# A change to a kernel

A Trainium2 kernel in Tile. Each change is traced through the code before it is run; then its result is given, and at the end why.

## The inputs

From the reference program:

~~~python
D_MODEL = 1024
BATCH = 1
SEQ = 256
DEPTH = 2
HEAD_DIM = 64
N_HEADS_A = D_MODEL // (2 * HEAD_DIM)
N_HEADS_B = D_MODEL // (2 * HEAD_DIM)
N_KV_B = N_HEADS_B // 4
N_HEADS_C = D_MODEL // HEAD_DIM
WINDOW_B = 128
DILATION_PAIRS = ((128, 1), (512, 4), (2048, 16))
BLOCK = 128
D_FF = 4 * D_MODEL
EPS = 1e-6
EVEN_IN_WIDTH = 3 * N_HEADS_A * HEAD_DIM + N_HEADS_B * HEAD_DIM + 2 * N_KV_B * HEAD_DIM
EVEN_MIX_WIDTH = (N_HEADS_A + N_HEADS_B) * HEAD_DIM
ODD_IN_WIDTH = 3 * N_HEADS_C * HEAD_DIM + N_HEADS_C
ODD_MIX_WIDTH = N_HEADS_C * HEAD_DIM
N_MIXERS = 2
N_ML_LAYERS = (DEPTH + 1) // 2
N_NSA_LAYERS = DEPTH // 2
RMS_EPS = 1e-6
LN_EPS = 1e-6
NEG_INF = -1e30
ML_INNER = 2 * D_MODEL
ML_HEADS = 4
ML_DH = ML_INNER // ML_HEADS
ML_CONV = 4
ML_QKV_BLK = 4
ML_NBLK = ML_INNER // ML_QKV_BLK
ML_CHUNK = 64
NSA_HEADS = 16
NSA_GROUPS = 4
NSA_HPG = NSA_HEADS // NSA_GROUPS
NSA_DK = 64
NSA_DV = 64
NSA_INNER = NSA_HEADS * NSA_DV
ROPE_DIM = NSA_DK // 4
CMP_BLOCK = 32
def setup_inputs(seed=0):
    out = dict(first_inputs(seed))
    for name, value in second_inputs(seed + 1).items():
        if name != "x":
            out[name + "_2"] = value
    return out
def setup_inputs(seed=0):
    import zlib
    import numpy as np
    out = dict(_drawn_inputs(seed))
    spreads = {}
    factors = {'g_mix': 3.781,
     'a_q_gain': 8.0,
     'a_k_gain': 8.0,
     'b_q_gain': 8.0,
     'b_k_gain': 8.0,
     'c_q_gain': 8.0,
     'c_k_gain': 8.0,
     'ml_norm_2': 3.593,
     'ml_conv_b_2': 3.734,
     'ml_ln_w_2': 8.0,
     'ml_skip_2': 8.0,
     'nsa_norm_2': 8.0,
     'nsa_b_gate_2': 29.739,
     'nsa_cmp_pe_2': 8.0,
     'final_norm_2': 25.84,
     'b_sinks': 38.913}
    for name, (base, spread) in spreads.items():
        noise = np.random.default_rng([zlib.crc32(name.encode()), seed]).standard_normal(out[name].shape)
        drawn = base * np.exp(spread * noise) if base else spread * noise
        out[name] = __import__('jax').numpy.asarray(drawn.astype(out[name].dtype))
    for name, factor in factors.items():
        out[name] = (out[name] * factor).astype(out[name].dtype)
    return out
~~~

## The kernel

This version passes the check below. Parts that the changes do not touch are left out, as marked.

~~~python
import numpy as np
import concourse.bass as bass
import concourse.tile as tile
from concourse import mybir
F32 = mybir.dt.float32
F32R = mybir.dt.float32r
I32 = mybir.dt.int32
AF = mybir.ActivationFunctionType
ALU = mybir.AluOpType
AX = mybir.AxisListType
P = 128
T = 256
KT = 8
EPS = 1e-6
BIG = 1e30
L0_A = 8
L0_IN = 9
L0_OUT = 4
L1_IN = 12
L1_OUT = 4
MLP_CH = 16
ML_IN = 16
ML_OUT = 8
class Cols:
    def __init__(self, **widths):
        self.at, n = {}, 0
        for k, w in widths.items():
            self.at[k] = (n, w)
            n += w
        self.n = n
    def __call__(self, t, k):
        o, w = self.at[k]
        return t[:, o:o + w]
    def fill(self, arrays):
        out = np.zeros((P, self.n), np.float32)
        for k, a in arrays.items():
            o, w = self.at[k]
            a = np.asarray(a, np.float32).reshape(a.shape[0], -1)
            assert a.shape[1] == w, (k, a.shape, w)
            out[:a.shape[0], o:o + w] = a
        return out
VEC = Cols(g=56, hg=6, sink=8, bf=1, cw=64, cb=16, lnw=16, skip=16, bif=8, bg=48, pe=32)
CST = Cols(ident=128, causal=256, mlmask=256, gmask=32, vmask=32, cc=32, ss=32, cmp=30, any=2,
           sel=16, cnt=1)
MLW = Cols(wq=64, wk=64, wv=64, wqr=256, wif=1536)
class Builder:
    def __init__(self, tc, aps):
        self.tc, self.nc, self.d = tc, tc.nc, aps
        self.chunk_no = 0
    def raw_chunk(self):
        w = self.ring.tile([P, 2048], F32, name="wraw", tag="wraw", bufs=3)
        self.nc.sync.dma_start(out=w, in_=self.d["w"][self.chunk_no])
        self.chunk_no += 1
        return w
    def chunk(self):
        nc = self.nc
        w = self.raw_chunk()
        hi = self.ring.tile([P, 2048], F32R, name="whi", tag="whi", bufs=3)
        lo = self.ring.tile([P, 2048], F32R, name="wlo", tag="wlo", bufs=3)
        for s in (slice(0, 1024), slice(1024, 2048)):
            nc.scalar.activation(hi[:, s], w[:, s], AF.Copy)
            nc.vector.tensor_tensor(lo[:, s], w[:, s], hi[:, s].bitcast(F32), op=ALU.subtract)
        return hi, lo
    def split(self, hi, lo, src):
        self.nc.scalar.activation(hi, src, AF.Copy)
        self.nc.vector.tensor_tensor(lo, src, hi.bitcast(F32), op=ALU.subtract)
    def gemm_tok(self, n=512):
        nc = self.nc
        ps = [self.pg.tile([P, 512], F32, name="g", tag="g") for _ in range(2)]
# ... lines 70 to 82 left out
    def gemm_small(self, hi, lo, n):
        nc = self.nc
        ps = self.pg.tile([P, 512], F32, name="g", tag="g")
# ... lines 86 to 96 left out
    def bank(self):
        return {"ps": self.pg.tile([P, 2, T], F32, name="g", tag="g"), "new": True}
    def bank_add(self, bank, w, blk, acts, last):
        nc = self.nc
        hi, lo = w
        for i, (ah, al) in enumerate(acts):
            for j in range(2):
                s = slice((blk + 2 * i + j) * P, (blk + 2 * i + j + 1) * P)
                o = bank["ps"][:, j]
                nc.tensor.matmul(o, hi[:, s], ah, start=bank["new"], stop=False)
                bank["new"] = False
                nc.tensor.matmul(o, hi[:, s], al, start=False, stop=False)
                nc.tensor.matmul(o, lo[:, s], ah, start=False, stop=last and j == 1 and i == len(acts) - 1)
    def gemm_feat(self):
        b = self.bank()
        self.bank_add(b, self.chunk(), 0, [(self.xh[:, k], self.xl[:, k]) for k in range(KT)], True)
        return b["ps"]
    def rsqrt(self, y, v):
        nc = self.nc
        n = v.shape[-1]
        t = self.small.tile([P, n], F32, name="rs_t", tag=f"rs_t{n}", bufs=2)
        nc.vector.tensor_scalar(t.bitcast(I32), v.bitcast(I32), 1, None, op0=ALU.logical_shift_right)
        nc.vector.tensor_scalar(y.bitcast(I32), t.bitcast(I32), -1.0, float(0x5F3759DF),
                                op0=ALU.mult, op1=ALU.add)
        for c in (3.0, 12.0, 768.0):
            nc.vector.tensor_tensor(t, y, y, op=ALU.mult)
            nc.vector.tensor_tensor(t, t, v, op=ALU.mult)
            nc.vector.scalar_tensor_tensor(y, t, c, y, op0=ALU.subtract, op1=ALU.mult)
        nc.vector.tensor_scalar(y, y, -1.0 / 8192.0, None, op0=ALU.mult)
    def norm_tile(self, kt, gi):
# ... lines 127 to 133 left out
        if kt == 0:
            self.acc = self.small.tile([P, T], F32, name="acc", tag="acc", bufs=1)
            nc.scalar.activation(self.acc, x, AF.Square)
        else:
            sq = self.small.tile([P, T], F32, name="sq", tag="sq", bufs=2)
            nc.scalar.activation(sq, x, AF.Square)
            nc.vector.tensor_tensor(self.acc, self.acc, sq, op=ALU.add)
    def norm_end(self, kind):
        nc = self.nc
        ps = self.pa.tile([P, 512], F32, name="a", tag="a")
        for b in range(2):
            nc.tensor.matmul(ps[:, b:b + 1], self.acc[:, b * P:(b + 1) * P], self.ones, start=True, stop=True)
        v = self.small.tile([P, 2], F32, name="nv", tag="nv", bufs=2)
        r = self.small.tile([P, 2], F32, name="nr", tag="nr", bufs=2)
        nc.vector.tensor_scalar(v, ps[:, :2], 1.0 / 1024.0, EPS, op0=ALU.mult, op1=ALU.add)
        if kind == "rsqrt":
            self.rsqrt(r, v)
        else:
            nc.vector.reciprocal(r, v)
        self.rstd = r
    def rstd_row(self, scale=1.0):
        nc = self.nc
        ps = self.pa.tile([P, 512], F32, name="a", tag="a")
        for b in range(2):
            nc.tensor.matmul(ps[:, b * P:(b + 1) * P], self.rstd[:, b:b + 1].to_broadcast([P, P]),
                             self.ident, start=True, stop=True)
        row = self.small.tile([P, T], F32, name="row", tag="row", bufs=2)
        nc.scalar.activation(row, ps[:, :T], AF.Copy, scale=scale)
        return row
    def residual(self, n0, ps, gi, row=None):
        nc = self.nc
        x = self.xT[:, n0:n0 + 2]
        if row is not None:
            t = self.small.tile([P, 2, T], F32, name="res", tag="res", bufs=1)
            nc.vector.tensor_tensor(t, ps, row.unsqueeze(1).to_broadcast([P, 2, T]), op=ALU.mult)
            ps = t
        nc.vector.tensor_tensor(x, ps, x, op=ALU.add)
        for kt in (n0, n0 + 1):
            self.norm_tile(kt, gi)
    def out_proj(self):
        banks = [self.bank() for _ in range(4)]
        def add(acts, last, gi=None):
            for q in range(2):
                w = self.chunk()
                for i in range(2):
                    n = 2 * q + i
                    self.bank_add(banks[n], w, 8 * i, acts, last)
                    if last:
                        self.residual(2 * n, banks[n]["ps"], gi)
        return add
    def mlp(self, gi_next):
        nc, tc = self.nc, self.tc
        with tc.tile_pool(name="mlp", bufs=2) as pool:
            hh = pool.tile([P, 32, T], F32R, name="hh", tag="hh", bufs=1)
            hl = pool.tile([P, 32, T], F32R, name="hl", tag="hl", bufs=1)
            for n in range(16):
                ps = self.gemm_feat()
                r = pool.tile([P, 2, T], F32, name="relu", tag="relu")
                s = pool.tile([P, 2, T], F32, name="rsq", tag="rsq")
# ... lines 193 to 203 left out
    def tok_evac(self, pool, ps, tag, sq=None, width=512, bufs=1):
        nc = self.nc
        t = pool.tile([P, 2, width], F32, name=tag, tag=tag, bufs=bufs)
        for b in range(2):
            nc.scalar.activation(t[:, b], ps[b], AF.Copy, scale=self.rstd[:, b:b + 1])
            if sq is not None:
                ss, nh = sq
                s = pool.tile([P, width], F32, name="hsq", tag="hsq", bufs=2)
                nc.scalar.activation(s[:, :nh * 64], ps[b][:, :nh * 64], AF.Square, scale=self.rstd[:, b:b + 1])
                nc.vector.tensor_reduce(ss[:, b], s[:, :nh * 64].rearrange("p (h d) -> p h d", d=64),
                                        axis=AX.X, op=ALU.add)
        return t
    def head_norm(self, pool, ss, tiles):
        nc = self.nc
        n = ss.shape[1] * ss.shape[2]
        v = pool.tile([P, n], F32, name="hv", tag=f"hv{n}", bufs=1)
        r = pool.tile([P, 2, n // 2], F32, name="hr", tag=f"hr{n}", bufs=1)
# ... lines 221 to 229 left out
    def to_feat(self, dst, t, c0, scale=None):
        nc = self.nc
        ps = self.pa.tile([P, 512], F32, name="a", tag="a")
        for b in range(2):
            nc.tensor.transpose(ps[:, b * P:(b + 1) * P], t[:, b, c0:c0 + P], self.ident)
        if scale is None:
            nc.scalar.activation(dst, ps[:, :T], AF.Copy)
        else:
            nc.scalar.activation(dst, ps[:, :T], AF.Copy, scale=scale)
    def softmax(self, pool, s, table, e0, e1, gate=None, nsink=None, sink=None):
        nc = self.nc
        L = pool.tile([P, 384], F32, name="L", tag="L", bufs=3)
        nm = pool.tile([P, 2], F32, name="nm", tag="nm", bufs=4)
        den = pool.tile([P, 2], F32, name="den", tag="den", bufs=4)
        blocks = ((0, slice(0, 128), slice(128, 256)), (1, slice(128, 384), slice(0, 256)))
        for b, c, tb in blocks:
            nc.vector.tensor_tensor_reduce(L[:, c], s[:, c], table[:, tb], op0=ALU.add, op1=ALU.min, scale=-1.0,
                                           scalar=BIG if nsink is None else nsink, accum_out=nm[:, b:b + 1])
        for b, c, tb in blocks:
            nc.scalar.activation(L[:, c], L[:, c], AF.Exp, bias=nm[:, b:b + 1], scale=-1.0,
                                 accum_out=den[:, b:b + 1])
        if sink is not None:
            es = pool.tile([P, 2], F32, name="es", tag="es", bufs=4)
            nc.scalar.activation(es, nm, AF.Exp, bias=sink, scale=1.0)
            nc.vector.tensor_tensor(den, den, es, op=ALU.add)
        inv = pool.tile([P, 2], F32, name="inv", tag="inv", bufs=4)
        nc.vector.reciprocal(inv, den)
        if gate is not None:
            nc.vector.tensor_tensor(inv, inv, gate, op=ALU.mult)
        for b, c, tb in blocks:
            nc.vector.tensor_scalar(L[:, c], L[:, c], inv[:, b:b + 1], None, op0=ALU.mult)
        return L
    def weights_T(self, pool, L):
        nc = self.nc
        ps = self.pa.tile([P, 512], F32, name="a", tag="a")
        for i in range(3):
            nc.tensor.transpose(ps[:, i * P:(i + 1) * P], L[:, i * P:(i + 1) * P], self.ident)
        pt = pool.tile([P, 384], F32, name="pt", tag="pt", bufs=3)
        nc.scalar.activation(pt, ps[:, :384], AF.Copy)
        return pt
    def scores(self, q, k, e0, extra=None):
        nc = self.nc
        s = self.pa.tile([P, 512], F32, name="a", tag="a")
        for c, t0, w in ((0, 0, P), (P, P, 2 * P)):
            nc.tensor.matmul(s[:, c:c + w], q[e0:e0 + 64, t0:t0 + P], k[e0:e0 + 64, :w],
                             start=True, stop=extra is None)
            if extra is not None:
                sel, rows = extra
                nc.tensor.matmul(s[:, c:c + w], sel, rows[:, :w], start=False, stop=True)
        return s
    def pv(self, o, e0, pt, v, c0, start, stop):
        nc = self.nc
        nc.tensor.matmul(o[e0:e0 + 64, :T], v[:, 0, c0:c0 + 64], pt[:, :T], start=start, stop=False)
        nc.tensor.matmul(o[e0:e0 + 64, P:T], v[:, 1, c0:c0 + 64], pt[:, T:], start=False, stop=stop)
    def causal_heads(self, pool, qT, kT, kidx, v, vcol, tables, yh, yl, npair, extra=None, sinks=None):
        for p in range(npair):
            o = self.pa.tile([P, 512], F32, name="a", tag="a")
            for e in range(2):
                h = 2 * p + e
                s = self.scores(qT[:, p], kT[:, kidx(p)], 64 * e, extra(h) if extra else None)
                kw = {}
                if sinks is not None:
                    kw = dict(nsink=sinks[0][:, h:h + 1], sink=sinks[1][:, h:h + 1])
                L = self.softmax(pool, s, tables(h), 0, 0, **kw)
                pt = self.weights_T(pool, L)
                self.pv(o, 64 * e, pt, v, vcol(p, e), True, True)
            self.split(yh[:, p], yl[:, p], o[:, :T])
    def layer0(self):
        nc, tc = self.nc, self.tc
        hg = VEC(self.vec, "hg")
        with tc.tile_pool(name="l0", bufs=2) as pool:
            tabs = pool.tile([P, 16, T], F32, name="tabs", tag="tabs", bufs=1)
            for i in range(2):
                nc.gpsimd.dma_start(out=tabs[:, 8 * i:8 * i + 8], in_=self.d["tabs"][:, 8 * i:8 * i + 8])
            gk = pool.tile([P, 2], F32, name="gk", tag="gk", bufs=1)
# ... lines 305 to 307 left out
            nsink = pool.tile([P, 8], F32, name="nsink", tag="nsink", bufs=1)
            sink = VEC(self.vec, "sink")
            nc.vector.tensor_scalar(nsink, sink, -1.0, None, op0=ALU.mult)
            qT = pool.tile([P, 8, T], F32, name="qT", tag="qT", bufs=1)
            kT = pool.tile([P, 5, T], F32, name="kT", tag="kT", bufs=1)
            yh = pool.tile([P, 8, T], F32R, name="yh", tag="yh", bufs=1)
            yl = pool.tile([P, 8, T], F32R, name="yl", tag="yl", bufs=1)
            ss = pool.tile([P, 2, 16], F32, name="ssA", tag="ssA", bufs=1)
            sb = pool.tile([P, 2, 10], F32, name="ssB", tag="ssB", bufs=1)
# ... lines 317 to 338 left out
    def layer1(self):
        nc, tc = self.nc, self.tc
        hg = VEC(self.vec, "hg")
        with tc.tile_pool(name="l1", bufs=2) as pool:
            wf = pool.tile([P, KT, 16], F32, name="wf", tag="wf", bufs=1)
            nc.gpsimd.dma_start(out=wf, in_=self.d["wf"])
            wfh = pool.tile([P, KT, 16], F32R, name="wfh", tag="wfh", bufs=1)
            wfl = pool.tile([P, KT, 16], F32R, name="wfl", tag="wfl", bufs=1)
            self.split(wfh, wfl, wf)
            gk = pool.tile([P, 1], F32, name="gk1", tag="gk1", bufs=1)
            nc.vector.scalar_tensor_tensor(gk, hg[:, 4:5], 0.125, hg[:, 5:6], op0=ALU.mult, op1=ALU.mult)
            qT = pool.tile([P, 8, T], F32, name="qT", tag="qT", bufs=1)
            kT = pool.tile([P, 8, T], F32, name="kT", tag="kT", bufs=1)
            yh = pool.tile([P, 8, T], F32R, name="yh", tag="yh", bufs=1)
            yl = pool.tile([P, 8, T], F32R, name="yl", tag="yl", bufs=1)
            negc = pool.tile([112, T], F32R, name="negc", tag="negc", bufs=1)
            nc.vector.memset(negc.bitcast(F32), 0.0)
            causal = CST(self.cst, "causal")
            def forget():
                ps = self.pa.tile([P, 512], F32, name="a", tag="a")
                o = ps[:16, :T]
                for kt in range(KT):
                    nc.tensor.matmul(o, wfh[:, kt], self.xh[:, kt], start=kt == 0, stop=False)
                    nc.tensor.matmul(o, wfh[:, kt], self.xl[:, kt], start=False, stop=False)
                    nc.tensor.matmul(o, wfl[:, kt], self.xh[:, kt], start=False, stop=kt == KT - 1)
                row = self.rstd_row()
                f = pool.tile([16, T], F32, name="f", tag="f", bufs=1)
                a = pool.tile([16, T], F32, name="fa", tag="fa", bufs=1)
                nc.vector.tensor_tensor(f, o, row[:16], op=ALU.mult)
                nc.vector.tensor_scalar(f, f, VEC(self.vec, "bf")[:16], None, op0=ALU.add)
                self.log_sigmoid(f, a)
                one = pool.tile([16, T], F32, name="fone", tag="fone", bufs=1)
                nc.vector.memset(one, 1.0)
                c = pool.tile([16, T], F32, name="fc", tag="fc", bufs=1)
                nc.vector.tensor_tensor_scan(c, one, f, 0.0, op0=ALU.mult, op1=ALU.add)
                for o in (0, 64):
                    nc.scalar.activation(negc[o:o + 16], c, AF.Copy, scale=-1.0)
                    nc.vector.scalar_tensor_tensor(negc[o + 32:o + 48], c, -1.0, negc[:16].bitcast(F32),
                                                   op0=ALU.mult, op1=ALU.subtract)
            def extra(h0):
                return lambda h: (self.selr[64 * (h % 2):64 * (h % 2) + 48, h0 + h:h0 + h + 1].to_broadcast([48, P]),
                                  negc[64 * (h % 2):64 * (h % 2) + 48])
            add = None
            for g in range(2):
                ss = pool.tile([P, 2, 16], F32, name="ss1", tag="ss1", bufs=2)
# ... lines 384 to 400 left out
    def log_sigmoid(self, f, a):
        nc = self.nc
        nc.vector.scalar_tensor_tensor(a, f, -1.0, f, op0=ALU.mult, op1=ALU.min)
        nc.scalar.activation(a, a, AF.Exp)
        nc.scalar.activation(a, a, AF.Ln, bias=1.0)
        nc.vector.scalar_tensor_tensor(f, f, 0.0, a, op0=ALU.min, op1=ALU.subtract)
    def mlstm(self):
        nc, tc = self.nc, self.tc
        vec, cst = self.vec, self.cst
        with tc.tile_pool(name="ml", bufs=2) as pool:
            G = pool.tile([P, 16, 4], F32, name="G", tag="G", bufs=1)
            W8 = pool.tile([P, 2, 16, 8], F32, name="W8", tag="W8", bufs=1)
            wv = pool.tile([P, 16, 4], F32, name="wv", tag="wv", bufs=1)
            cw = pool.tile([P, 64], F32, name="cw", tag="cw", bufs=1)
            cb = pool.tile([P, 16], F32, name="cb", tag="cb", bufs=1)
            with tc.tile_pool(name="mlw", bufs=1) as tmp:
                mlw = tmp.tile([P, MLW.n], F32, name="mlw", tag="mlw")
                nc.gpsimd.dma_start(out=mlw, in_=self.d["mlw"])
                t = tmp.tile([P, 512], F32, name="mlt", tag="mlt")
                w3 = tmp.tile([P, 16, 8], F32, name="mlw3", tag="mlw3")
# ... lines 421 to 439 left out
            xc = pool.tile([P, 16, T], F32, name="xc", tag="xc", bufs=1)
            v = pool.tile([P, 2, 2048], F32, name="mv", tag="mv", bufs=1)
            yk = pool.tile([P, 4, T], F32, name="yk", tag="yk", bufs=1)
            zs = pool.tile([P, 16, T], F32, name="zs", tag="zs", bufs=1)
            gps = self.pa.tile([P, 2, 8], F32, name="a", tag="a")
            row = None
            for n in range(8):
                ps = self.gemm_feat()
                if n == 0:
                    self.norm_end("rsqrt")
                    row = self.rstd_row()
                    row2 = self.small.tile([P, T], F32, name="row2", tag="row2", bufs=1)
                    nc.vector.tensor_scalar(row2, row, 0.5, None, op0=ALU.mult)
                xi = pool.tile([P, 2, T + 3], F32, name="xi", tag="xi", bufs=2)
                nc.vector.memset(xi[:, :, :3], 0.0)
                nc.vector.tensor_tensor(xi[:, :, 3:], ps, row.unsqueeze(1).to_broadcast([P, 2, T]), op=ALU.mult)
                vps = self.pa.tile([P, 2, T], F32, name="a", tag="a")
                for j in range(2):
                    f = 2 * n + j
                    c = pool.tile([P, T], F32, name="cv", tag="cv", bufs=2)
# ... lines 460 to 464 left out
                    u = pool.tile([P, T], F32, name="cu", tag="cu", bufs=2)
                    nc.scalar.activation(u, c, AF.Tanh)
                    nc.vector.scalar_tensor_tensor(xc[:, f], u, 1.0, c, op0=ALU.add, op1=ALU.mult)
                    bd = pool.tile([P, P], F32, name="bd", tag="bd", bufs=2)
# ... lines 469 to 471 left out
                    for b in range(2):
                        xb = xi[:, j, 3 + b * P:3 + (b + 1) * P]
                        nc.tensor.matmul(vps[:, b, j * P:(j + 1) * P], xb, bd, start=True, stop=True)
                        nc.tensor.matmul(gps[:, b], xc[:, f, b * P:(b + 1) * P], W8[:, 0, f],
                                         start=f == 0 and b == 0, stop=False)
                        nc.tensor.matmul(gps[:, b], xb, W8[:, 1, f], start=False, stop=f == 15 and b == 1)
                nc.scalar.activation(v[:, :, 2 * n * P:(2 * n + 2) * P], vps, AF.Copy)
            gt = pool.tile([P, 2, 8], F32, name="gt", tag="gt", bufs=1)
            nc.vector.tensor_tensor(gt, gps, VEC(vec, "bif").unsqueeze(1).to_broadcast([P, 2, 8]), op=ALU.add)
            ft = pool.tile([P, 2, 4], F32, name="ft", tag="ft", bufs=1)
            fa = pool.tile([P, 2, 4], F32, name="mfa", tag="mfa", bufs=1)
            nc.vector.tensor_copy(ft, gt[:, :, 4:])
            self.log_sigmoid(ft, fa)
            gp = self.pa.tile([P, 512], F32, name="a", tag="a")
            for b in range(2):
                nc.tensor.transpose(gp[:4, b * P:(b + 1) * P], gt[:, b, :4], self.ident)
                nc.tensor.transpose(gp[:4, T + b * P:T + (b + 1) * P], ft[:, b], self.ident)
            gr = pool.tile([4, 2, T], F32, name="gr", tag="gr", bufs=1)
            nc.scalar.activation(gr.rearrange("p a t -> p (a t)"), gp[:4], AF.Copy)
            one = pool.tile([4, T], F32, name="mone", tag="mone", bufs=1)
            nc.vector.memset(one, 1.0)
            bc = pool.tile([4, T], F32, name="mb", tag="mb", bufs=1)
            nc.vector.tensor_tensor_scan(bc, one, gr[:, 1], 0.0, op0=ALU.mult, op1=ALU.add)
            er = pool.tile([4, T], F32, name="me", tag="me", bufs=1)
            nc.vector.tensor_tensor(er, gr[:, 0], bc, op=ALU.subtract)
            mr = pool.tile([4, T], F32, name="mm", tag="mm", bufs=1)
            nc.vector.tensor_tensor_scan(mr, one, er, 0.0, op0=ALU.mult, op1=ALU.max)
            mrow = pool.tile([4, T], F32, name="mrow", tag="mrow", bufs=1)
            nc.vector.tensor_tensor(mrow, bc, mr, op=ALU.add)
            cp = self.pa.tile([P, 2, 2, 4], F32, name="a", tag="a")
            for b in range(2):
                nc.tensor.transpose(cp[:, 0, b], er[:, b * P:(b + 1) * P], self.ident[:4, :4])
                nc.tensor.transpose(cp[:, 1, b], mrow[:, b * P:(b + 1) * P], self.ident[:4, :4])
            ec = pool.tile([P, 2, 4], F32, name="ec", tag="ec", bufs=1)
            nc.vector.tensor_copy(ec, cp[:, 0])
            floor = pool.tile([P, 2, 4], F32, name="floor", tag="floor", bufs=1)
            nc.scalar.activation(floor, cp[:, 1], AF.Exp, scale=-1.0)
            mlm = CST(cst, "mlmask")
            ys = []
            for h in range(4):
                for n in range(2):
                    kps = self.pa.tile([P, 2, T], F32, name="a", tag="a")
                    for j in range(2):
                        f = 4 * h + 2 * n + j
                        bd = pool.tile([P, P], F32, name="bd", tag="bd", bufs=2)
                        nc.vector.tensor_tensor(bd.rearrange("p (m i) -> p m i", i=4),
                                                CST(cst, "gmask").unsqueeze(2).to_broadcast([P, 32, 4]),
                                                G[:, f].unsqueeze(1).to_broadcast([P, 32, 4]), op=ALU.mult)
                        nc.tensor.matmul(kps[:, j], bd, xc[:, f], start=True, stop=True)
                    nc.scalar.activation(yk[:, 2 * n:2 * n + 2], kps, AF.Copy)
                mp = self.pa.tile([P, 512], F32, name="a", tag="a")
                nc.tensor.matmul(mp[:, :T], self.ident[:4, h:h + 1].to_broadcast([4, P]), mr,
                                 start=True, stop=True)
                w = pool.tile([P, 384], F32, name="mw", tag="mw", bufs=2)
                nc.vector.scalar_tensor_tensor(w[:, :T], mp[:, :T], ec[:, 0, h:h + 1], mlm,
                                               op0=ALU.subtract, op1=ALU.max)
                nc.vector.scalar_tensor_tensor(w[:, T:], mp[:, P:T], ec[:, 1, h:h + 1], mlm[:, :P],
                                               op0=ALU.subtract, op1=ALU.max)
                nc.scalar.activation(w, w, AF.Exp, scale=-1.0)
                sp = self.pa.tile([P, 512], F32, name="a", tag="a")
                for k in range(4):
                    nc.tensor.matmul(sp[:, :T], yk[:, k, :P], xc[:, 4 * h + k], start=k == 0, stop=k == 3)
                for k in range(4):
                    nc.tensor.matmul(sp[:, T:384], yk[:, k, P:], xc[:, 4 * h + k, P:],
                                     start=k == 0, stop=k == 3)
                nc.vector.tensor_tensor(w, sp[:, :384], w, op=ALU.mult)
                hn = []
                for b in range(2):
                    np_ = self.pa.tile([P, 512], F32, name="a", tag="a")
                    dp = self.pa.tile([P, 512], F32, name="a", tag="a")
                    for s in range(b + 1):
                        pw = w[:, b * P:(b + 1) * P] if s == 0 else w[:, T:]
                        nc.tensor.matmul(np_, pw, v[:, s, h * 512:(h + 1) * 512], start=s == 0, stop=s == b)
                        nc.tensor.matmul(dp[:, :1], pw, self.ones, start=s == 0, stop=s == b)
                    st = pool.tile([P, 8], F32, name="lst", tag="lst", bufs=2)
                    bn = pool.tile([P, 6], F32, name="lbn", tag="lbn", bufs=2)
                    ag = pool.tile([P, 2], F32, name="lag", tag="lag", bufs=2)
                    nc.vector.tensor_scalar(st[:, 0:1], dp[:, :1], -1.0, None, op0=ALU.mult)
                    nc.vector.tensor_tensor(st[:, 0:1], st[:, 0:1], dp[:, :1], op=ALU.max)
                    nc.vector.tensor_tensor(st[:, 0:1], st[:, 0:1], floor[:, b, h:h + 1], op=ALU.max)
# ... lines 552 to 558 left out
                    x = pool.tile([P, 512], F32, name="hn", tag="hn", bufs=2)
                    nc.vector.tensor_scalar(x, np_, ag[:, 0:1], st[:, 5:6], op0=ALU.subtract, op1=ALU.mult)
                    hn.append(x)
                for n in range(2):
                    tp = self.pa.tile([P, 2, T], F32, name="a", tag="a")
                    for j in range(2):
                        f = 4 * h + 2 * n + j
                        for b in range(2):
                            nc.tensor.transpose(tp[:, j, b * P:(b + 1) * P],
                                                hn[b][:, (2 * n + j) * P:(2 * n + j + 1) * P], self.ident)
                        nc.scalar.activation(xc[:, f], xc[:, f], AF.Copy, scale=VEC(vec, "skip")[:, f:f + 1])
                        nc.vector.scalar_tensor_tensor(xc[:, f], tp[:, j], VEC(vec, "lnw")[:, f:f + 1], xc[:, f],
                                                       op0=ALU.mult, op1=ALU.add)
            for n in range(8):
# ... lines 573 to 575 left out
                u = pool.tile([P, 2, T], F32, name="zu", tag="zu", bufs=1)
# ... lines 577 to 580 left out
            for h in range(4):
                yh = pool.tile([P, 4, T], F32R, name="yh", tag="yh", bufs=1)
                yl = pool.tile([P, 4, T], F32R, name="yl", tag="yl", bufs=1)
# ... lines 584 to 589 left out
    def nsa(self):
        nc, tc = self.nc, self.tc
        vec, cst = self.vec, self.cst
        with tc.tile_pool(name="nsa", bufs=2) as pool:
            wgr = pool.tile([P, KT * 48 + 256], F32, name="wgr", tag="wgr", bufs=1)
            nc.gpsimd.dma_start(out=wgr, in_=self.d["wg"])
            w2 = wgr[:, KT * 48:].rearrange("p (s c) -> p s c", s=2)
            wgh = pool.tile([P, KT, 48], F32R, name="wgh", tag="wgh", bufs=1)
            wgl = pool.tile([P, KT, 48], F32R, name="wgl", tag="wgl", bufs=1)
            self.split(wgh, wgl, wgr[:, :KT * 48].rearrange("p (k c) -> p k c", k=KT))
            E = pool.tile([P, 2, 4, P], F32, name="E", tag="E", bufs=1)
            Ev = E.rearrange("p s g (c k) -> p s g c k", k=8)
            row = None
            for s in range(2):
                ps = self.gemm_feat()
                if s == 0:
                    self.norm_end("rsqrt")
                    row = self.rstd_row()
                    row2 = self.small.tile([P, T], F32, name="row2", tag="row2", bufs=1)
# ... lines 609 to 617 left out
            kcT = pool.tile([P, 4, 15], F32, name="kcT", tag="kcT", bufs=1)
            vc = pool.tile([15, 4, 64], F32, name="vc", tag="vc", bufs=1)
            pe = VEC(vec, "pe").rearrange("p (s k) -> p s k", s=2)
            for s in range(2):
                w1 = self.raw_chunk()
                hp = self.pa.tile([P, 512], F32, name="a", tag="a")
                for k in range(16):
                    wk = w1[:, k * P:(k + 1) * P]
                    nc.tensor.matmul(hp[:, 0:60].rearrange("p (g c) -> p g c", g=4), wk,
                                     Ev[:, s, :, k // 8:k // 8 + 15, k % 8], start=k == 0, stop=False)
                    nc.tensor.matmul(hp[:, 60:61], wk, pe[:, s, k:k + 1], start=False, stop=k == 15)
                pb = pool.tile([P, 1], F32, name="pb", tag="pb", bufs=2)
                nc.vector.tensor_scalar(pb, hp[:, 60:61], 0.5, None, op0=ALU.mult)
                hc = pool.tile([P, 60], F32, name="hc", tag="hc", bufs=2)
                nc.vector.tensor_scalar(hc, hp[:, :60], 0.5, pb, op0=ALU.mult, op1=ALU.add)
                hu = pool.tile([P, 60], F32, name="hu", tag="hu", bufs=2)
                nc.scalar.activation(hu, hc, AF.Tanh)
                nc.vector.scalar_tensor_tensor(hc, hu, 1.0, hc, op0=ALU.add, op1=ALU.mult)
                op = self.pa.tile([P, 512], F32, name="a", tag="a")
# ... lines 637 to 644 left out
            q = pool.tile([P, 2, 1024], F32, name="nq", tag="nq", bufs=1)
            qr = pool.tile([P, 2, 1024], F32, name="nqr", tag="nqr", bufs=1)
            cc = CST(cst, "cc").rearrange("p (b c) -> p b c", b=2)
            sn = CST(cst, "ss").rearrange("p (b c) -> p b c", b=2)
            def rope(dst, src, nh, b):
                s3 = src.rearrange("p (h d) -> p h d", d=64)
                d3 = dst.rearrange("p (h d) -> p h d", d=64)
                a = pool.tile([P, 16, 16], F32, name="ra", tag="ra", bufs=1)
                t = pool.tile([P, 16, 16], F32, name="rt", tag="rt", bufs=1)
                nc.vector.tensor_tensor(a[:, :nh], s3[:, :, :16], cc[:, b].unsqueeze(1).to_broadcast([P, nh, 16]),
                                        op=ALU.mult)
                nc.vector.tensor_tensor(t[:, :nh, :8], s3[:, :, 8:16],
                                        sn[:, b, :8].unsqueeze(1).to_broadcast([P, nh, 8]), op=ALU.mult)
                nc.vector.tensor_tensor(t[:, :nh, 8:], s3[:, :, :8],
                                        sn[:, b, 8:].unsqueeze(1).to_broadcast([P, nh, 8]), op=ALU.mult)
                nc.vector.tensor_tensor(d3[:, :, :16], a[:, :nh], t[:, :nh], op=ALU.add)
# ... lines 661 to 668 left out
            for s in range(2):
# ... lines 670 to 672 left out
                kT = pool.tile([P, 2, T], F32, name="nkT", tag=f"nkT{s}", bufs=1)
# ... lines 674 to 678 left out
            gate = pool.tile([P, 2, 3, 16], F32, name="gate", tag="gate", bufs=1)
# ... lines 680 to 690 left out
            qT = pool.tile([P, 8, T], F32, name="nqT", tag="nqT", bufs=1)
            qrT = pool.tile([P, 8, T], F32, name="nqrT", tag="nqrT", bufs=1)
            zs = pool.tile([P, 8, T], F32, name="nzs", tag="nzs", bufs=1)
            yh = pool.tile([P, 8, T], F32R, name="yh", tag="yh", bufs=1)
            yl = pool.tile([P, 8, T], F32R, name="yl", tag="yl", bufs=1)
            causal = CST(cst, "causal")
            cmpm = CST(cst, "cmp").rearrange("p (b c) -> p b c", b=2)
            def zproj(n):
                ps = self.gemm_feat()
                z = zs[:, 2 * n:2 * n + 2]
                nc.vector.tensor_tensor(z, ps, row2.unsqueeze(1).to_broadcast([P, 2, T]), op=ALU.mult)
                u = pool.tile([P, 2, T], F32, name="zu", tag="zu", bufs=1)
                nc.scalar.activation(u, z, AF.Tanh)
                nc.vector.scalar_tensor_tensor(z.rearrange("p j t -> p (j t)"), u.rearrange("p j t -> p (j t)"), 1.0,
                                               z.rearrange("p j t -> p (j t)"), op0=ALU.add, op1=ALU.mult)
            def pair(p):
                self.to_feat(qrT[:, p], qr, p * P)
                self.to_feat(qT[:, p], q, p * P)
                o = self.pa.tile([P, 512], F32, name="a", tag="a")
                for e in range(2):
                    h, g, e0 = 2 * p + e, 2 * (p // 4) + e, 64 * e
                    for s in range(2):
                        sc = self.scores(qrT[:, p], kvT[s][:, p // 4], e0)
                        L = self.softmax(pool, sc, causal, 0, 0, gate=gate[:, :, 1 + s, h])
                        pt = self.weights_T(pool, L)
                        self.pv(o, e0, pt, kv[s], T + g * 64, s == 0, False)
                    sc = self.pa.tile([P, 2, 15], F32, name="a", tag="a")
                    for b in range(2):
                        nc.tensor.matmul(sc[:, b], qT[e0:e0 + 64, p, b * P:(b + 1) * P], kcT[e0:e0 + 64, g],
                                         start=True, stop=True)
                    L = pool.tile([P, 2, 15], F32, name="cL", tag="cL", bufs=2)
                    nm = pool.tile([P, 2], F32, name="nm", tag="nm", bufs=4)
                    den = pool.tile([P, 2], F32, name="den", tag="den", bufs=4)
                    for b in range(2):
                        nc.vector.tensor_tensor_reduce(L[:, b], sc[:, b], cmpm[:, b], op0=ALU.add, op1=ALU.min,
                                                       scale=-1.0, scalar=2 * BIG, accum_out=nm[:, b:b + 1])
                    for b in range(2):
                        nc.scalar.activation(L[:, b], L[:, b], AF.Exp, bias=nm[:, b:b + 1], scale=-1.0,
                                             accum_out=den[:, b:b + 1])
                    inv = pool.tile([P, 2], F32, name="inv", tag="inv", bufs=4)
                    nc.vector.reciprocal(inv, den)
                    nc.vector.tensor_tensor(inv, inv, gate[:, :, 0, h], op=ALU.mult)
                    nc.vector.tensor_tensor(L, L, inv.unsqueeze(2).to_broadcast([P, 2, 15]), op=ALU.mult)
                    tp = self.pa.tile([P, 512], F32, name="a", tag="a")
                    for b in range(2):
                        nc.tensor.transpose(tp[:15, b * P:(b + 1) * P], L[:, b], self.ident)
                    pt = pool.tile([15, T], F32, name="cpt", tag="cpt", bufs=2)
                    nc.scalar.activation(pt, tp[:15, :T], AF.Copy)
                    nc.tensor.matmul(o[e0:e0 + 64, :T], vc[:, g], pt, start=False, stop=True)
                y = pool.tile([P, T], F32, name="ny", tag="ny", bufs=2)
                nc.vector.tensor_tensor(y, o[:, :T], zs[:, p], op=ALU.mult)
                self.split(yh[:, p], yl[:, p], y)
# ... lines 743 to 749 left out
    def finish(self):
        nc = self.nc
        self.norm_end("rsqrt")
        row = self.rstd_row()
        with self.tc.tile_pool(name="fin", bufs=3) as pool:
            for n in range(4):
                o = pool.tile([P, 2, T], F32, name="fo", tag="fo")
                for j in range(2):
                    kt = 2 * n + j
                    g = VEC(self.vec, "g")[:, 48 + kt:49 + kt]
                    nc.vector.scalar_tensor_tensor(o[:, j], self.xT[:, kt], g, row, op0=ALU.mult, op1=ALU.mult)
                nc.sync.dma_start(out=self.d["out"][:, 2 * n:2 * n + 2], in_=o)
    def build(self, upto=99):
        nc, tc = self.nc, self.tc
        with tc.tile_pool(name="keep", bufs=1) as keep, \
                tc.tile_pool(name="ring", bufs=3) as self.ring, \
                tc.tile_pool(name="small", bufs=2) as self.small, \
                tc.tile_pool(name="pg", bufs=4, space=bass.MemoryType.PSUM) as self.pg, \
                tc.tile_pool(name="pa", bufs=4, space=bass.MemoryType.PSUM) as self.pa:
            self.vec = keep.tile([P, VEC.n], F32, name="vec", tag="vec")
            self.cst = keep.tile([P, CST.n], F32, name="cst", tag="cst")
            self.xT = keep.tile([P, KT, T], F32, name="xT", tag="xT")
            self.xh = keep.tile([P, KT, T], F32R, name="xh", tag="xh")
            self.xl = keep.tile([P, KT, T], F32R, name="xl", tag="xl")
            self.ones = keep.tile([P, 1], F32, name="ones", tag="ones")
            self.selr = keep.tile([112, 16], F32R, name="selr", tag="selr")
# ... lines 776 to 790 left out
def perm_heads(a, order, axis):
    s = list(a.shape)
    a = a.reshape(s[:axis] + [-1, 64] + s[axis + 1:])
    return np.take(a, order, axis=axis).reshape(s)
PERM_B = [0, 4, 1, 5, 2, 6, 3, 7]
PERM_N = [0, 4, 1, 5, 2, 6, 3, 7, 8, 12, 9, 13, 10, 14, 11, 15]
def pack_tok(w):
    n = w.shape[1]
    per = 2048 // n
    return w.reshape(-1, per, P, n).transpose(0, 2, 1, 3).reshape(-1, P, 2048)
def pack_feat(w, kgroup, npair_per_chunk):
    k, n = w.shape[0] // P, w.shape[1] // P
    a = w.reshape(k // kgroup, kgroup, P, n // (2 * npair_per_chunk), npair_per_chunk, 2, P)
    return a.transpose(0, 3, 2, 4, 1, 5, 6).reshape(k // kgroup, n // (2 * npair_per_chunk), P, 2048)
def pack_in(w):
    return pack_feat(w, 8, 1).reshape(-1, P, 2048)
def pack_out(w):
    return pack_feat(w, 4, 2).reshape(-1, P, 2048)
def pack_down(w):
    return pack_feat(w, 8, 1).transpose(1, 0, 2, 3).reshape(-1, P, 2048)
# ... lines 811 to 834 left out
    def feat(v):
        return v.reshape(-1, P).T
# ... lines 837 to 890 left out
def kernel(**inputs):
    import concourse.bacc as bacc
    from concourse.bass_utils import run_bass_kernel_spmd
    arrays = layout(inputs)
    nc = bacc.Bacc("TRN2", target_bir_lowering=False, num_devices=1)
    aps = {k: nc.dram_tensor(f"in_{k}", a.shape, F32, kind="ExternalInput").ap() for k, a in arrays.items()}
    aps["out"] = nc.dram_tensor("out_y", (P, KT, T), F32, kind="ExternalOutput").ap()
    with tile.TileContext(nc) as tc:
        Builder(tc, aps).build()
    r = run_bass_kernel_spmd(nc, [{f"in_{k}": a for k, a in arrays.items()}], core_ids=[0])
    y = np.asarray(r.results[0]["out_y"])
    return np.ascontiguousarray(y.transpose(2, 1, 0).reshape(1, T, 1024))
~~~

## The check

Each version is built for the chip and then run in the instruction-level simulator with its race detector on. The run must end, and the outputs must be finite and agree with the reference within bounds. A version can fail by a data race, a semaphore race, a deadlock, NaN or inf, wrong values, a read of memory that it has not written, or a refusal by the build. The simulator fills memory that was never written with NaN and refuses most reads of bytes that still belong to an earlier tile. Tile gives a tile its slot at its first write; tiles of one tag take their slots in the order in which the code first writes them, while other ready work may be reordered; a deadlock over slots is found when the kernel is built. The race detector takes semaphore waits and drains, with what follows from them, as order. Queue order serves between TensorE's matmuls and transposes, except in the row-tile case below; on another engine it does not order a compute instruction's write after an earlier compute instruction's read, whatever the distance. It also counts as data races, when nothing orders them, two engines on one PSUM bank and 32-partition quadrant, reads included; two matmuls from different row tiles of one tiling mode into one bank and quadrant; and two Pool instructions in which different Q7 cores both read or both write the same 16 partitions, the cores being counted from each operand's start partition. A wait on an engine's compute instruction covers its earlier compute instructions. Most reads of SBUF or PSUM bytes last written under another tensor's name are refused, padding included.

## Change 1, to the kernel above

~~~diff
--- before.py
+++ after.py
@@ -13,6 +13,7 @@
 KT = 8
 EPS = 1e-6
 BIG = 1e30
+PSUM = dict(s=2, t=1, o=1)
 L0_A = 8
 L0_IN = 9
 L0_OUT = 4
@@ -140,7 +141,7 @@
             nc.vector.tensor_tensor(self.acc, self.acc, sq, op=ALU.add)
     def norm_end(self, kind):
         nc = self.nc
-        ps = self.pa.tile([P, 512], F32, name="a", tag="a")
+        ps = self.pa.tile([P, 512], F32, name="t", tag="t", bufs=PSUM["t"])
         for b in range(2):
             nc.tensor.matmul(ps[:, b:b + 1], self.acc[:, b * P:(b + 1) * P], self.ones, start=True, stop=True)
         v = self.small.tile([P, 2], F32, name="nv", tag="nv", bufs=2)
@@ -153,7 +154,7 @@
         self.rstd = r
     def rstd_row(self, scale=1.0):
         nc = self.nc
-        ps = self.pa.tile([P, 512], F32, name="a", tag="a")
+        ps = self.pa.tile([P, 512], F32, name="t", tag="t", bufs=PSUM["t"])
         for b in range(2):
             nc.tensor.matmul(ps[:, b * P:(b + 1) * P], self.rstd[:, b:b + 1].to_broadcast([P, P]),
                              self.ident, start=True, stop=True)
@@ -229,7 +230,7 @@
             h0 += nh
     def to_feat(self, dst, t, c0, scale=None):
         nc = self.nc
-        ps = self.pa.tile([P, 512], F32, name="a", tag="a")
+        ps = self.pa.tile([P, 512], F32, name="t", tag="t", bufs=PSUM["t"])
         for b in range(2):
             nc.tensor.transpose(ps[:, b * P:(b + 1) * P], t[:, b, c0:c0 + P], self.ident)
         if scale is None:
@@ -261,7 +262,7 @@
         return L
     def weights_T(self, pool, L):
         nc = self.nc
-        ps = self.pa.tile([P, 512], F32, name="a", tag="a")
+        ps = self.pa.tile([P, 512], F32, name="t", tag="t", bufs=PSUM["t"])
         for i in range(3):
             nc.tensor.transpose(ps[:, i * P:(i + 1) * P], L[:, i * P:(i + 1) * P], self.ident)
         pt = pool.tile([P, 384], F32, name="pt", tag="pt", bufs=3)
@@ -269,7 +270,7 @@
         return pt
     def scores(self, q, k, e0, extra=None):
         nc = self.nc
-        s = self.pa.tile([P, 512], F32, name="a", tag="a")
+        s = self.pa.tile([P, 512], F32, name="s", tag="s", bufs=PSUM["s"])
         for c, t0, w in ((0, 0, P), (P, P, 2 * P)):
             nc.tensor.matmul(s[:, c:c + w], q[e0:e0 + 64, t0:t0 + P], k[e0:e0 + 64, :w],
                              start=True, stop=extra is None)
@@ -283,7 +284,7 @@
         nc.tensor.matmul(o[e0:e0 + 64, P:T], v[:, 1, c0:c0 + 64], pt[:, T:], start=False, stop=stop)
     def causal_heads(self, pool, qT, kT, kidx, v, vcol, tables, yh, yl, npair, extra=None, sinks=None):
         for p in range(npair):
-            o = self.pa.tile([P, 512], F32, name="a", tag="a")
+            o = self.pa.tile([P, 512], F32, name="o", tag="o", bufs=PSUM["o"])
             for e in range(2):
                 h = 2 * p + e
                 s = self.scores(qT[:, p], kT[:, kidx(p)], 64 * e, extra(h) if extra else None)
@@ -355,7 +356,7 @@
             nc.vector.memset(negc.bitcast(F32), 0.0)
             causal = CST(self.cst, "causal")
             def forget():
-                ps = self.pa.tile([P, 512], F32, name="a", tag="a")
+                ps = self.pa.tile([P, 512], F32, name="t", tag="t", bufs=PSUM["t"])
                 o = ps[:16, :T]
                 for kt in range(KT):
                     nc.tensor.matmul(o, wfh[:, kt], self.xh[:, kt], start=kt == 0, stop=False)
@@ -441,7 +442,7 @@
             v = pool.tile([P, 2, 2048], F32, name="mv", tag="mv", bufs=1)
             yk = pool.tile([P, 4, T], F32, name="yk", tag="yk", bufs=1)
             zs = pool.tile([P, 16, T], F32, name="zs", tag="zs", bufs=1)
-            gps = self.pa.tile([P, 2, 8], F32, name="a", tag="a")
+            gps = self.pa.tile([P, 2, 8], F32, name="o", tag="o", bufs=PSUM["o"])
             row = None
             for n in range(8):
                 ps = self.gemm_feat()
@@ -453,7 +454,7 @@
                 xi = pool.tile([P, 2, T + 3], F32, name="xi", tag="xi", bufs=2)
                 nc.vector.memset(xi[:, :, :3], 0.0)
                 nc.vector.tensor_tensor(xi[:, :, 3:], ps, row.unsqueeze(1).to_broadcast([P, 2, T]), op=ALU.mult)
-                vps = self.pa.tile([P, 2, T], F32, name="a", tag="a")
+                vps = self.pa.tile([P, 2, T], F32, name="s", tag="s", bufs=PSUM["s"])
                 for j in range(2):
                     f = 2 * n + j
                     c = pool.tile([P, T], F32, name="cv", tag="cv", bufs=2)
@@ -482,7 +483,7 @@
             fa = pool.tile([P, 2, 4], F32, name="mfa", tag="mfa", bufs=1)
             nc.vector.tensor_copy(ft, gt[:, :, 4:])
             self.log_sigmoid(ft, fa)
-            gp = self.pa.tile([P, 512], F32, name="a", tag="a")
+            gp = self.pa.tile([P, 512], F32, name="t", tag="t", bufs=PSUM["t"])
             for b in range(2):
                 nc.tensor.transpose(gp[:4, b * P:(b + 1) * P], gt[:, b, :4], self.ident)
                 nc.tensor.transpose(gp[:4, T + b * P:T + (b + 1) * P], ft[:, b], self.ident)
@@ -498,7 +499,7 @@
             nc.vector.tensor_tensor_scan(mr, one, er, 0.0, op0=ALU.mult, op1=ALU.max)
             mrow = pool.tile([4, T], F32, name="mrow", tag="mrow", bufs=1)
             nc.vector.tensor_tensor(mrow, bc, mr, op=ALU.add)
-            cp = self.pa.tile([P, 2, 2, 4], F32, name="a", tag="a")
+            cp = self.pa.tile([P, 2, 2, 4], F32, name="t", tag="t", bufs=PSUM["t"])
             for b in range(2):
                 nc.tensor.transpose(cp[:, 0, b], er[:, b * P:(b + 1) * P], self.ident[:4, :4])
                 nc.tensor.transpose(cp[:, 1, b], mrow[:, b * P:(b + 1) * P], self.ident[:4, :4])
@@ -510,7 +511,7 @@
             ys = []
             for h in range(4):
                 for n in range(2):
-                    kps = self.pa.tile([P, 2, T], F32, name="a", tag="a")
+                    kps = self.pa.tile([P, 2, T], F32, name="s", tag="s", bufs=PSUM["s"])
                     for j in range(2):
                         f = 4 * h + 2 * n + j
                         bd = pool.tile([P, P], F32, name="bd", tag="bd", bufs=2)
@@ -519,7 +520,7 @@
                                                 G[:, f].unsqueeze(1).to_broadcast([P, 32, 4]), op=ALU.mult)
                         nc.tensor.matmul(kps[:, j], bd, xc[:, f], start=True, stop=True)
                     nc.scalar.activation(yk[:, 2 * n:2 * n + 2], kps, AF.Copy)
-                mp = self.pa.tile([P, 512], F32, name="a", tag="a")
+                mp = self.pa.tile([P, 512], F32, name="s", tag="s", bufs=PSUM["s"])
                 nc.tensor.matmul(mp[:, :T], self.ident[:4, h:h + 1].to_broadcast([4, P]), mr,
                                  start=True, stop=True)
                 w = pool.tile([P, 384], F32, name="mw", tag="mw", bufs=2)
@@ -528,7 +529,7 @@
                 nc.vector.scalar_tensor_tensor(w[:, T:], mp[:, P:T], ec[:, 1, h:h + 1], mlm[:, :P],
                                                op0=ALU.subtract, op1=ALU.max)
                 nc.scalar.activation(w, w, AF.Exp, scale=-1.0)
-                sp = self.pa.tile([P, 512], F32, name="a", tag="a")
+                sp = self.pa.tile([P, 512], F32, name="s", tag="s", bufs=PSUM["s"])
                 for k in range(4):
                     nc.tensor.matmul(sp[:, :T], yk[:, k, :P], xc[:, 4 * h + k], start=k == 0, stop=k == 3)
                 for k in range(4):
@@ -537,8 +538,8 @@
                 nc.vector.tensor_tensor(w, sp[:, :384], w, op=ALU.mult)
                 hn = []
                 for b in range(2):
-                    np_ = self.pa.tile([P, 512], F32, name="a", tag="a")
-                    dp = self.pa.tile([P, 512], F32, name="a", tag="a")
+                    np_ = self.pa.tile([P, 512], F32, name="s", tag="s", bufs=PSUM["s"])
+                    dp = self.pa.tile([P, 512], F32, name="t", tag="t", bufs=PSUM["t"])
                     for s in range(b + 1):
                         pw = w[:, b * P:(b + 1) * P] if s == 0 else w[:, T:]
                         nc.tensor.matmul(np_, pw, v[:, s, h * 512:(h + 1) * 512], start=s == 0, stop=s == b)
@@ -560,7 +561,7 @@
                     nc.vector.tensor_scalar(x, np_, ag[:, 0:1], st[:, 5:6], op0=ALU.subtract, op1=ALU.mult)
                     hn.append(x)
                 for n in range(2):
-                    tp = self.pa.tile([P, 2, T], F32, name="a", tag="a")
+                    tp = self.pa.tile([P, 2, T], F32, name="t", tag="t", bufs=PSUM["t"])
                     for j in range(2):
                         f = 4 * h + 2 * n + j
                         for b in range(2):
@@ -620,7 +621,7 @@
             pe = VEC(vec, "pe").rearrange("p (s k) -> p s k", s=2)
             for s in range(2):
                 w1 = self.raw_chunk()
-                hp = self.pa.tile([P, 512], F32, name="a", tag="a")
+                hp = self.pa.tile([P, 512], F32, name="s", tag="s", bufs=PSUM["s"])
                 for k in range(16):
                     wk = w1[:, k * P:(k + 1) * P]
                     nc.tensor.matmul(hp[:, 0:60].rearrange("p (g c) -> p g c", g=4), wk,
@@ -633,7 +634,7 @@
                 hu = pool.tile([P, 60], F32, name="hu", tag="hu", bufs=2)
                 nc.scalar.activation(hu, hc, AF.Tanh)
                 nc.vector.scalar_tensor_tensor(hc, hu, 1.0, hc, op0=ALU.add, op1=ALU.mult)
-                op = self.pa.tile([P, 512], F32, name="a", tag="a")
+                op = self.pa.tile([P, 512], F32, name="t", tag="t", bufs=PSUM["t"])
                 if s == 0:
                     nc.tensor.matmul(op[:, :60], w2[:, 0], hc, start=True, stop=True)
                     nc.scalar.activation(kcT.rearrange("p g c -> p (g c)"), op[:, :60], AF.Copy, scale=0.125)
@@ -706,7 +707,7 @@
             def pair(p):
                 self.to_feat(qrT[:, p], qr, p * P)
                 self.to_feat(qT[:, p], q, p * P)
-                o = self.pa.tile([P, 512], F32, name="a", tag="a")
+                o = self.pa.tile([P, 512], F32, name="o", tag="o", bufs=PSUM["o"])
                 for e in range(2):
                     h, g, e0 = 2 * p + e, 2 * (p // 4) + e, 64 * e
                     for s in range(2):
@@ -714,7 +715,7 @@
                         L = self.softmax(pool, sc, causal, 0, 0, gate=gate[:, :, 1 + s, h])
                         pt = self.weights_T(pool, L)
                         self.pv(o, e0, pt, kv[s], T + g * 64, s == 0, False)
-                    sc = self.pa.tile([P, 2, 15], F32, name="a", tag="a")
+                    sc = self.pa.tile([P, 2, 15], F32, name="s", tag="s", bufs=PSUM["s"])
                     for b in range(2):
                         nc.tensor.matmul(sc[:, b], qT[e0:e0 + 64, p, b * P:(b + 1) * P], kcT[e0:e0 + 64, g],
                                          start=True, stop=True)
@@ -731,7 +732,7 @@
                     nc.vector.reciprocal(inv, den)
                     nc.vector.tensor_tensor(inv, inv, gate[:, :, 0, h], op=ALU.mult)
                     nc.vector.tensor_tensor(L, L, inv.unsqueeze(2).to_broadcast([P, 2, 15]), op=ALU.mult)
-                    tp = self.pa.tile([P, 512], F32, name="a", tag="a")
+                    tp = self.pa.tile([P, 512], F32, name="t", tag="t", bufs=PSUM["t"])
                     for b in range(2):
                         nc.tensor.transpose(tp[:15, b * P:(b + 1) * P], L[:, b], self.ident)
                     pt = pool.tile([15, T], F32, name="cpt", tag="cpt", bufs=2)
@@ -765,7 +766,7 @@
                 tc.tile_pool(name="ring", bufs=3) as self.ring, \
                 tc.tile_pool(name="small", bufs=2) as self.small, \
                 tc.tile_pool(name="pg", bufs=4, space=bass.MemoryType.PSUM) as self.pg, \
-                tc.tile_pool(name="pa", bufs=4, space=bass.MemoryType.PSUM) as self.pa:
+                tc.tile_pool(name="pa", bufs=1, space=bass.MemoryType.PSUM) as self.pa:
             self.vec = keep.tile([P, VEC.n], F32, name="vec", tag="vec")
             self.cst = keep.tile([P, CST.n], F32, name="cst", tag="cst")
             self.xT = keep.tile([P, KT, T], F32, name="xT", tag="xT")
~~~

### Trace

1. Hunks in order.
- New constant `PSUM = dict(s=2, t=1, o=1)`.
- `norm_end`, `rstd_row`, `to_feat`, `weights_T`: tag "a" becomes tag "t", one slot.
- `scores`: "a" becomes "s", two slots.
- `causal_heads`: `o` goes to tag "o", one slot.
- `forget` in `layer1`: `ps` goes to "t".
- `mlstm`: `gps` to "o"; `vps`, `kps`, `mp`, `sp`, `np_` to "s"; `gp`, `cp`, `dp`, `tp` to "t".
- `nsa`: `hp` and the compressed `sc` to "s"; `op` and `tp` to "t"; `o` in `pair` to "o".
- `build`: pool `pa` goes from `bufs=4` to `bufs=1`. Shapes, operands and instructions do not change.

2. Space. `pg` has tag "g" with four slots. A tile of `[P, 512]` F32 is 2048 bytes per partition, one bank; `[P, 2, T]` is also 2048 bytes; `[P, 2, 8]`, `[P, 2, 2, 4]` and `[P, 2, 15]` pad to one bank. `pa` has 2 + 1 + 1 = 4 banks. The total is 8 of the 8 banks that the Trainium skill's PSUM page gives. A ninth bank would appear only if some unprinted line still used tag "a"; every printed "a" is renamed. The total is exactly full and fits.

3. The question for each tag is the largest number of tiles that live together. Before, four slots were shared by all uses; now "t" has one. So any place where a second "t" tile must be written before the first one's last read is a cycle. Each "t" site needs this test.

4. `norm_end`: `ps` is written by two matmuls and read by `nc.vector.tensor_scalar(v, ps[:, :2], ...)`. Nothing of tag "t" is written between. `rsqrt` uses SBUF tiles only. The tile dies at that read.

5. `rstd_row`: two matmuls write `ps`, `nc.scalar.activation(row, ps[:, :T], AF.Copy, scale=scale)` reads it and the function returns `row`, an SBUF tile. Its own life is short, but its callers may hold a "t" tile when they call it. In `mlstm` and `nsa` the call follows `norm_end`, whose tile is dead after `v`. In `finish` the same holds.

6. `to_feat` and `weights_T`: transposes write, one activation reads at once. In `causal_heads` the sequence per head is `scores` (s), `softmax` (SBUF), `weights_T` (t), `pv` (o). At p=0, e=0 the slot of "t" is taken and freed by the copy into `pt`; at e=1 it is taken again. `o` is held over both heads, in its own bank, and freed by the `split` reads before p=1 first writes it. No cycle there.

7. `forget`, which takes `ps` from "t". By hand:
- `ps = self.pa.tile([P, 512], F32, name="t", tag="t", bufs=PSUM["t"])`, `o = ps[:16, :T]`.
- For kt = 0 three matmuls write `o`, the first with `start=True`; the first of them gives `ps` the only slot of "t". At kt = 4 and kt = 7 three more write it, 24 in all.
- Then `row = self.rstd_row()`. Inside, a new tile of tag "t" is made and its first matmul, `nc.tensor.matmul(ps[:, b * P:(b + 1) * P], ...)` with b = 0, needs a slot.
- Only after that comes `nc.vector.tensor_tensor(f, o, row[:16], op=ALU.mult)`, the one read of `o` in the function.

8. Could the slot be free when `rstd_row` writes? The release of `ps` in `forget` depends on all its accessors, and the read by `tensor_tensor` is one of them. That read needs `row`. `row` is written by the activation in `rstd_row`, which needs the two matmuls of the second "t" tile. Those need the slot that `ps` holds. So the chain closes on itself: second tile waits for release of the first, release waits for `f`, `f` waits for `row`, `row` waits for the second tile.

9. Could reordering break the cycle by giving the second tile the slot first? Tiles of one tag are first written in the order in which the code writes them; the matmuls into `o` stand before `rstd_row`. So `ps` of `forget` has the slot first on every schedule. In the kernel before the change both tiles were of tag "a" with four slots, so the second took another bank and the read went ahead.

10. Is the later rebinding `for o in (0, 64)` relevant? It rebinds the Python name after the tensor read; it does not shorten or change the tile's life before that. Is `forget` called? Its call sits in the lines left out of `layer1`. The printed `extra` reads `negc`, and the printed writes of useful values into `negc` are in `forget` alone, apart from the zero memset; the function is meant to run, and a layer without it would have no forget gate. The call is taken as present.

11. Remaining places, briefly. `mlstm`, gates: `gps` in "o" is first written in the n = 0 trip and lives to `gt`; during n = 0..7 only "s" tiles (`vps`) and, at n = 0, earlier-written "t" tiles are used, so no second "o" is asked for. `gp` is read into `gr` before `cp` is written from `er` and `mrow`, which come from `gr`; one "t" slot suffices.

12. `mlstm`, heads: `kps` for n = 0 and 1 is copied to `yk`; `mp` is read by two `scalar_tensor_tensor` before `sp`'s reader; two "s" slots turn over. For b = 0 `np_` (s) and `dp` (t) are written interleaved, s = 0 only; for b = 1 over s = 0 and 1. They hold different tags, and `dp` is read by `st` operations that need no other "t" tile in the printed lines; 552 to 558 are left out. `tp` follows after both `hn` tiles. It closes as far as printed.

13. `nsa`: `hp` (s) is read into `pb` and `hc`, and `hc` feeds `op` (t). In `pair`, `o` is written by `pv` for s = 0, e = 0, and is held while four `sc`/`pt` rounds, two compressed `sc` and two `tp` use "s" and "t". Each of those is read before the next of its tag needs the slot, and `y` frees `o` before the next pair. `sc` of the compressed branch goes to a different bank from `o`. No cycle.

14. Weighing: bank space fits, operands are unchanged, and sharing within a slot is guarded by Tile's releases. One place fails, `forget`: two tiles of tag "t", one slot, the second needed to compute the other operand of the first one's only reader. It is certain on every schedule and is met while the kernel is built, before any value is computed. The forecast is a deadlock over the slot of tag "t".

Verdict before the run: it deadlocks (chance of passing: 3 in 100).

### Result

The version deadlocked.

~~~text
DeadlockException: Deadlock detected!
Tile t_3387 (needed by I-3388, InstMatmult from kernel.py::159) is waiting for a slot of tag 't' (without tag= or offset=, a tile's tag is its name) of pool 'pa' (bufs=1); all of that tag's slots are held by t_3362.
Tile whi_4488 (needed by I-4490, InstActivation from kernel.py::62) is waiting for a slot of tag 'whi' (without tag= or offset=, a tile's tag is its name) of pool 'ring' (bufs=3); all of that tag's slots are held by whi_4299, whi_4355, whi_4411.
Tile wraw_4697 (needed by I-4698, InstDMACopy from kernel.py::53) is waiting for a slot of tag 'wraw' (without tag= or offset=, a tile's tag is its name) of pool 'ring' (bufs=3); all of that tag's slots are held by wraw_4486, wraw_4571, wraw_4634.
If the tiles on a line above must be live at the same time, raise bufs= for their tag or give some of them another tag.
  line 899, in kernel: with tile.TileContext(nc) as tc:
~~~

## Trying a fix

Steps 7 to 9 found this fault. t_3362, the only holder of tag 't' in pool 'pa' (bufs=1), is the `ps` of `forget`; t_3387, wanted by matmul I-3388 at line 159, is the `ps` of `rstd_row`. The whi and wraw lines are likely knock-on waits.

~~~diff
--- before.py
+++ after.py
@@ -357,5 +357,5 @@
             causal = CST(self.cst, "causal")
             def forget():
-                ps = self.pa.tile([P, 512], F32, name="t", tag="t", bufs=PSUM["t"])
+                ps = self.pa.tile([P, 512], F32, name="s", tag="s", bufs=PSUM["s"])
                 o = ps[:16, :T]
                 for kt in range(KT):
~~~

In tag "s" the tile of `forget` leaves the slot of "t" to `rstd_row`, so `row` can be computed and `f` can release the tile. Tag "s" already has two slots, so the total stays at eight banks. No printed "s" tile is held across a call of `forget`. The remaining risk is a second slot cycle at one of the left-out lines in `layer1`, `mlstm` or `nsa`; the printed sites show none. Chance of passing: 93 in 100.

The patched version passed the check.

The run confirms that retagging `ps` in `forget` removes the slot cycle in the build and that the check passes; the patched version was not run on a chip. No cycle at a left-out line stopped it. The patch cures the fault and keeps all eight banks. It gives up one grouping: `forget` takes an "s" slot, which `scores` also uses. The single "o" slot is another candidate, but no run tested it.

## Why change 1 failed

The rule comes from the code and the stated slot order: a tile keeps its slot until its last reader has run, so that reader must not depend on a later tile that needs the same slot. Before the change both tiles were of tag "a" with four slots, and that protected the same order of lines.

On a chip. The build stops while the instructions are being ordered, so no program exists and nothing reaches a chip.

The trace in hindsight. Steps 7 to 9 decided the case and hold.

Step 13 miscounts `pair` by one: a pair has four `sc`/`pt` rounds (two e by two s), but `o` takes its slot at its first write, the `pv` that ends the first round, so it is held through three further rounds. Its two compressed `sc` and two `tp` are right, and its finding of no cycle stands. The 24 matmuls and 8 banks recount correctly.

Step 10 took the call of `forget` as present, since it stands in left-out lines; the passing run, in which only the tag of `ps` in `forget` differs, bears that out. Step 12 rested partly on left-out lines in the head loop, and step 2 on no unprinted "a" tile. The patched version settles these for the check.

To carry over. When a change leaves a tile's tag with fewer slots, check each later tile of the same tag, those allocated in helper calls included, that is first written between the first tile's first write and its last read. The build deadlocks where that read needs such a later tile and no slot of the tag can come free for it.
